# A change to a kernel

A Trainium2 kernel in Tile. Each change is traced through the code before it is run; then its result is given, and at the end why.

## The inputs

From the reference program:

~~~python
D_MODEL = 1024
BATCH = 1
SEQ = 256
DEPTH = 2
N_A_LAYERS = (DEPTH + 1) // 2
N_B_LAYERS = DEPTH - N_A_LAYERS
HEAD_DIM = 64
N_HEADS = D_MODEL // HEAD_DIM
N_KV = 4
GQA_R = N_HEADS // N_KV
KV_DIM = N_KV * HEAD_DIM
NUM_BUCKETS = 32
MAX_DISTANCE = 2048
CMP_BLOCK = 32
CMP_STRIDE = 16
CMP_HIDDEN = 256
SEL_BLOCK = 64
SEL_TOPN = 8
SEL_Q_CHUNK = 16
FORCE_BONUS = 100.0
WIN = 256
BAND_BLOCK = 128
DILATIONS = ((128, 1), (512, 4), (2048, 16))
N_DIL = len(DILATIONS)
FFN_HIDDEN = -(-8 * D_MODEL // (3 * 256)) * 256
RMS_EPS = 1e-6
NEG_INF = -1e30
A_IN_DIM = D_MODEL + 6 * KV_DIM + 3 * N_HEADS
B_Q_DIM = N_DIL * D_MODEL
SHARED_KV_DIM = N_DIL * 2 * KV_DIM
DEPTH_2 = 1
CHUNK = 64
Q_BLOCK = 128
A_HEADS = 8
A_HEAD_DIM = 64
A_WIDTH = A_HEADS * A_HEAD_DIM
IDX_HEADS = 4
IDX_DIM = 64
TOPK_MAX = 256
REL_BUCKETS = 32
REL_MAX_DIST = 128
SSM_GROUPS = 16
SSM_GROUP_CH = 16
SSM_WIDTH = SSM_GROUPS * SSM_GROUP_CH
SSM_STATE = 64
DT_MIN = 0.001
DT_MAX = 0.1
MEM_TOKENS = 256
def setup_inputs(seed=0):
    out = dict(first_inputs(seed))
    for name, value in second_inputs(seed + 1).items():
        if name != "x":
            out[name + "_2"] = value
    return out
def setup_inputs(seed=0):
    import zlib
    import numpy as np
    out = dict(_drawn_inputs(seed))
    spreads = {}
    factors = {'a_b_gate': 2.858,
     'a_pe_k': 4.849,
     'kv_norm': 2.996,
     'ffn1_norm_2': 4.311,
     'mix_norm_2': 3.569,
     'a_q_gain_2': 8.0,
     'a_k_gain_2': 8.0,
     'ssm_lambda_re_2': 64.0,
     'ssm_lambda_im_2': 27.008,
     'ssm_log_dt_2': 29.76,
     'ssm_b_re_2': 38.496,
     'ssm_b_im_2': 37.824,
     'ssm_c_re_2': 39.936,
     'ssm_c_im_2': 36.856,
     'mem_norm_2': 8.0,
     'm_q_gain_2': 8.0,
     'm_k_gain_2': 8.0,
     'ffn2_norm_2': 7.12,
     'final_norm_2': 7.801,
     'rel_bias_2': 3.456}
    for name, (base, spread) in spreads.items():
        noise = np.random.default_rng([zlib.crc32(name.encode()), seed]).standard_normal(out[name].shape)
        drawn = base * np.exp(spread * noise) if base else spread * noise
        out[name] = __import__('jax').numpy.asarray(drawn.astype(out[name].dtype))
    for name, factor in factors.items():
        out[name] = (out[name] * factor).astype(out[name].dtype)
    return out
~~~

## The kernel

This version passes the check below. Parts that the changes do not touch are left out, as marked.

~~~python
import itertools
import math
from contextlib import ExitStack
import numpy as np
import concourse.bass as bass
import concourse.tile as tile
from concourse import mybir
from concourse.bass import ds, ts
F32 = mybir.dt.float32
F32R = mybir.dt.float32r
AF = mybir.ActivationFunctionType
ALU = mybir.AluOpType
AX = mybir.AxisListType
PSUM = bass.MemoryType.PSUM
P = 128
S = 256
D = 1024
KD = D // P
FF = 2816
KF = FF // P
EPS = 1e-6
BIG = 1e30
AHEAD = 400
BEHIND = 100
GAP = 20
WARM = 16
NU = 384
GAINS = [
    "norm_mix0", "norm_ffn0", "kv_norm", "norm_mix1", "norm_ffn1", "final_norm",
    "ffn1_norm_2", "mix_norm_2", "mem_norm_2", "ffn2_norm_2", "final_norm_2",
]
def _layout():
    off, n = {}, 0
    for g in GAINS:
        off[g] = n
        n += KD
    for name, w in (
        ("pe_k0", 16), ("pe_k1", 16), ("pe_v0", 16), ("pe_v1", 16),
# ... lines 39 to 46 left out
VOFF, NVEC = _layout()
NSOON = VOFF["lam_re"]
COFF = {}
# ... lines 50 to 53 left out
NCON = _n
def _bucket_causal(d):
    if d < 16:
        return d
    k = 0
    while k < 15 and d ** 16 >= 16 ** 16 * 2 ** (7 * (k + 1)):
        k += 1
    return 16 + k
def _bucket_both(r):
    n = abs(r)
    if n < 8:
        b = n
    else:
        k = 0
        while k < 7 and n * n >= 64 * 2 ** (k + 1):
            k += 1
        b = 8 + k
    return b + (16 if r > 0 else 0)
def _shape_consts():
    con = np.zeros((P, NCON), np.float32)
# ... lines 74 to 96 left out
def blocks(t):
    return t.rearrange("p (b q) -> p b q", b=2)
def flipped(t):
    return blocks(t)[:, :, ::-1]
class Builder:
    def __init__(self, ctx, tc, A):
# ... lines 103 to 105 left out
        self.cpool = e(tc.tile_pool(name="const", bufs=1))
        self.xpool = e(tc.tile_pool(name="xres", bufs=1))
        self.pad(e(tc.tile_pool(name="pad0", bufs=1)), 192)
        self.xs_pool = e(tc.tile_pool(name="xsplit", bufs=2))
        self.pad(e(tc.tile_pool(name="pad1", bufs=1)), 320)
        self.raw = e(tc.tile_pool(name="raw", bufs=4))
        self.wsp = e(tc.tile_pool(name="wsplit", bufs=4))
        self.tmp = e(tc.tile_pool(name="tmp", bufs=2))
        self.pad(e(tc.tile_pool(name="pad2", bufs=1)), 320)
        self.mm = e(tc.tile_pool(name="mm", bufs=2, space=PSUM))
        self.sc = e(tc.tile_pool(name="sc", bufs=2, space=PSUM))
        self.tr = e(tc.tile_pool(name="tr", bufs=2, space=PSUM))
        self.ov = e(tc.tile_pool(name="ov", bufs=2, space=PSUM))
# ... lines 119 to 121 left out
        self.vec = self.cpool.tile([P, NSOON], F32, name="vec")
        self.gains = self.cpool.tile([P, KD * len(GAINS)], F32, name="gains")
        nc.scalar.dma_start(self.gains, A["vec"][:, :KD * len(GAINS)])
        self.con = self.cpool.tile([P, NCON], F32, name="con")
        self.ident = self.con[:, COFF["ident"]:COFF["ident"] + P]
        self.ones = self.cpool.tile([P, P], F32, name="ones")
        nc.vector.memset(self.ones, 1.0)
        self.mhalf = self.cpool.tile([P, 16], F32, name="mhalf")
        nc.gpsimd.memset(self.mhalf, -0.5)
        for _ in range(WARM):
            nc.tensor.matmul(self.bank("mm")[:, :P], self.ones, self.ones, start=True, stop=True)
    def rest(self):
        self.nc.sync.dma_start(self.con, self.A["con"])
        self.nc.sync.dma_start(self.vec, self.A["vec"][:, :NSOON])
    def pad(self, pool, nbytes):
        self.nc.gpsimd.memset(pool.tile([P, nbytes // 4], F32, name="pad"), 0.0)
    def n(self, s):
        self.uid += 1
        return f"{s}_{self.uid}"
    def v(self, name, w):
        o = VOFF[name]
        return self.vec[:, o:o + w] if o < NSOON else self.vec2[:, o - NSOON:o - NSOON + w]
    def load(self, w, r0, kb, c0, cols, dst=None):
        nc = self.nc
        t = self.raw.tile([P, 8 * 256], F32, tag="raw", name=self.n("raw"))
        v = t[:, :kb * cols].rearrange("p (k c) -> p k c", c=cols)
        nc.sync.dma_start(v, w[r0:r0 + kb * P, c0:c0 + cols].rearrange("(k p) c -> p k c", p=P))
        return v
    def split(self, v, kb, cols):
        nc = self.nc
        h = self.wsp.tile([P, 1024], F32R, tag="wh", name=self.n("wh"))
        l = self.wsp.tile([P, 1024], F32R, tag="wl", name=self.n("wl"))
        hv = h[:, :kb * cols].rearrange("p (k c) -> p k c", c=cols)
        lv = l[:, :kb * cols].rearrange("p (k c) -> p k c", c=cols)
        nc.scalar.activation(hv, v, AF.Copy)
        nc.vector.tensor_tensor(lv, v, hv.bitcast(F32), ALU.subtract)
        return [(hv[:, k], lv[:, k]) for k in range(kb)]
    def units(self, w, K, c0, cols=256, step=8):
        kbs = [min(8, K // P - k) for k in range(0, K // P, 8)]
        raws, r0 = [], 0
        for kb in kbs:
            raws.append((self.load(w, r0, kb, c0, cols), kb))
            r0 += kb * P
        g = P
        while 2 * g <= cols and 2 * g * kbs[0] <= 1024:
            g *= 2
        for c in range(0, cols, g):
            hl = [u for v, kb in raws for k in range(0, kb, step) for u in self.split(v[:, k:min(k + step, kb), c:c + g], min(step, kb - k), g)]
            for i in range(0, g, P):
                yield [(h[:, i:i + P], l[:, i:i + P]) for h, l in hl]
    def ahead(self, units):
        first = next(units)
        return itertools.chain([first], units)
    def wide_units(self, w, K, c0, cols):
        res = []
        n = 1024 // cols
        for k0 in range(0, K // P, 2 * n):
            kb = min(2 * n, K // P - k0)
            v = self.load(w, k0 * P, kb, c0, cols)
            for k in range(0, kb, n):
                m = min(n, kb - k)
                res += self.split(v[:, k:k + m, :], m, cols)
        return res
    def mm3(self, ps, pairs):
        nc = self.nc
        n = len(pairs)
        for i, ((sh, sl), (mh, ml)) in enumerate(pairs):
            nc.tensor.matmul(ps, sh, mh, start=(i == 0), stop=False)
            nc.tensor.matmul(ps, sh, ml, start=False, stop=False)
            nc.tensor.matmul(ps, sl, mh, start=False, stop=(i == n - 1))
    def bank(self, tag):
        return getattr(self, tag).tile([P, 512], F32, tag=tag, name=self.n(tag))
    def take(self):
        tag = "mm"
        if self.wide:
            tag = ("mm", "sc", "tr", "mm", "sc", "tr", "ov")[self.turn % 7]
            self.turn += 1
        return self.bank(tag)
    def proj(self, unit, X):
        o = self.take()[:, :S]
        self.mm3(o, list(zip(unit, X)))
        return o
    def proj_tok(self, wide, X, tb, cols):
        o = self.take()[:, :cols]
        sl = slice(tb * P, tb * P + P)
        self.mm3(o, [((xh[:, sl], xl[:, sl]), w) for (xh, xl), w in zip(X, wide)])
        return o
    def split_act(self, src, name, k, pool=None, flip=False):
        nc = self.nc
        src = flipped(src) if flip else blocks(src)
        pool, pre = (pool, name) if pool else (self.xs_pool, "x")
        h = pool.tile([P, S], F32R, tag=f"{pre}h{k}", name=self.n(name + "h"))
        l = pool.tile([P, S], F32R, tag=f"{pre}l{k}", name=self.n(name + "l"))
        h3, l3 = blocks(h), blocks(l)
        nc.scalar.activation(h3, src, AF.Copy)
        nc.vector.tensor_tensor(l3, src, h3.bitcast(F32), ALU.subtract)
        return h, l
    def gain(self, name, k):
        return self.gains[:, VOFF[name] + k:VOFF[name] + k + 1]
    def gsplit(self, x, g, k):
        nc = self.nc
        h = self.xs_pool.tile([P, S], F32R, tag=f"xh{k}", name=self.n("xh"))
        l = self.xs_pool.tile([P, S], F32R, tag=f"xl{k}", name=self.n("xl"))
        nc.scalar.activation(h, x, AF.Copy, scale=g)
        nc.vector.scalar_tensor_tensor(l, x, g, h.bitcast(F32), ALU.mult, ALU.subtract)
        return h, l
    def sq_begin(self):
        return self.tmp.tile([P, 2, S], F32, tag="sqacc", name=self.n("sqacc"), bufs=1)
    def sq_add(self, acc, x, k, scale=1.0, split=False):
        nc = self.nc
        if k == 0:
            nc.scalar.activation(acc[:, 0], x, AF.Square, scale=scale)
        elif k == KD - 1 and split:
            nc.scalar.activation(acc[:, 1], x, AF.Square, scale=scale)
        else:
            s = self.tmp.tile([P, S], F32, tag="sq", name=self.n("sq"), bufs=3)
            nc.scalar.activation(s, x, AF.Square, scale=scale)
            nc.gpsimd.tensor_tensor(acc[:, 0], acc[:, 0], s, ALU.add)
    def sq_sum(self, ps, acc, split=False):
        n = 2 if split else 1
        for tb in range(2):
            with self.tc.high_priority(offset=0 if split else -(AHEAD + GAP) * tb):
                for i in range(n):
                    self.nc.tensor.matmul(ps[:, tb:tb + 1], acc[:, i, tb * P:tb * P + P], self.ones[:, 0:1], start=(i == 0), stop=(i == n - 1))
    def rms(self, ss, gap=0):
        nc = self.nc
        res = []
        for tb in range(2):
            with self.tc.high_priority(offset=-gap * tb):
                v = self.tmp.tile([P, 1], F32, tag=f"rv{tb}", name=self.n("rv"))
                nc.vector.tensor_scalar(v, ss[:, tb:tb + 1], 1.0 / D, EPS, ALU.mult, ALU.add)
                r = self.tmp.tile([P, 1], F32, tag=f"rr{tb}", name=self.n("rr"), bufs=4)
                nc.gpsimd.tensor_tensor(r, v, self.mhalf[:, 0:1], ALU.pow)
                res.append(r)
        return res
    def rows(self, r):
        ps = self.bank("ov")[:, :S]
        for tb in range(2):
            self.row(ps, r, tb)
        return ps
    def row(self, ps, r, tb):
        self.nc.tensor.matmul(ps[:, tb * P:tb * P + P], r[tb].to_broadcast([P, P]), self.ident, start=True, stop=True)
    def rows_kept(self, r, more=0):
        R = self.tmp.tile([P, S], F32, tag="R", name=self.n("R"))
        ps = self.bank("ov")[:, :S]
        for tb in range(2):
            with self.tc.high_priority(offset=-(GAP + more) * tb):
                self.row(ps, r, tb)
                self.nc.vector.tensor_copy(R[:, tb * P:tb * P + P], ps[:, tb * P:tb * P + P])
        return R
    def rstd(self, acc, split=False):
        ps = self.bank("ov")
        self.sq_sum(ps, acc, split)
        r = self.rms(ps[:, 0:2], 0 if split else AHEAD + GAP)
        return self.rows_kept(r), r
    def norm_all(self, xs, gains, split=False):
        acc = self.sq_begin()
        X = [[] for _ in gains]
        with self.tc.high_priority(offset=AHEAD):
            for k in range(KD):
                for i, g in enumerate(gains):
                    X[i].append(self.gsplit(xs[k], self.gain(g, k), k))
            for k in range(KD):
                self.sq_add(acc, xs[k], k, split=split)
            R, r = self.rstd(acc, split)
        return X, R, r
    def norm_twice(self, pool, xs, first, second):
        nc = self.nc
        gg = pool.tile([P, KD], F32, name="gg")
        o1, o2 = VOFF[first], VOFF[second]
        nc.vector.tensor_tensor(gg, self.gains[:, o1:o1 + KD], self.gains[:, o2:o2 + KD], ALU.mult)
        acc, acc2 = self.sq_begin(), pool.tile([P, 2, S], F32, name="sqacc2")
        X = []
        with self.tc.high_priority(offset=AHEAD):
            for k in range(KD):
                X.append(self.gsplit(xs[k], gg[:, k:k + 1], k))
                self.sq_add(acc, xs[k], k)
                self.sq_add(acc2, xs[k], k, self.gain(first, k))
            ps = self.bank("ov")
            self.sq_sum(ps, acc)
            self.sq_sum(ps[:, 2:4], acc2)
            ss2 = pool.tile([P, 2], F32, name="ss2")
            nc.vector.tensor_copy(ss2, ps[:, 2:4])
            r1 = self.rms(ps[:, 0:2])
            for _ in range(2):
                for tb in range(2):
                    nc.vector.tensor_tensor(ss2[:, tb:tb + 1], ss2[:, tb:tb + 1], r1[tb], ALU.mult)
            r2 = self.rms(ss2)
            for tb in range(2):
                nc.vector.tensor_tensor(r2[tb], r2[tb], r1[tb], ALU.mult)
            R = self.rows_kept(r2, AHEAD)
        ps = self.bank("ov")[:, :S]
        for tb in range(2):
            with self.tc.high_priority(offset=-(4 + 2 * tb) * GAP):
                self.row(ps, r1, tb)
        self.scale(xs, first, ps)
        return X, R
    def ffn(self, xs, gain, w_up, w_down, factor, between=None, after=None, skew=0, split=False, end=None):
        nc, tc = self.nc, self.tc
        with tc.tile_pool(name=self.n("hid"), bufs=1) as hp:
            if skew:
                self.pad(hp, skew)
            if after:
                X, R = self.norm_twice(hp, xs, after, gain)
            else:
                (X,), R, _ = self.norm_all(xs, [gain], split)
            H = []
            self.hid = hp
            for mp in range(KF // 2):
                if mp in (2, 4) and between:
                    between(mp)
                ua = self.units(w_up, D, mp * 256)
                ub = self.units(w_up, D, FF + mp * 256)
                for c in range(2):
                    k = 2 * mp + c
                    pa = self.proj(next(ua), X)
                    pb = self.proj(next(ub), X)
                    a = hp.tile([P, S], F32, tag="fa", name=self.n("fa"), bufs=2)
                    nc.vector.tensor_tensor(a, pa, R, ALU.mult)
                    b = hp.tile([P, S], F32, tag="fb", name=self.n("fb"), bufs=2)
                    nc.vector.tensor_tensor(b, pb, R, ALU.mult)
                    nc.scalar.activation(a, a, AF.Silu)
                    nc.vector.tensor_tensor(b, a, b, ALU.mult)
                    h = hp.tile([P, S], F32R, name=self.n("hh"), tag=f"hh{k}")
                    l = hp.tile([P, S], F32R, name=self.n("hl"), tag=f"hl{k}")
                    nc.scalar.activation(h, b, AF.Copy)
                    nc.vector.tensor_tensor(l, b, h.bitcast(F32), ALU.subtract)
                    H.append((h, l))
            self.out_proj(xs, w_down, FF, H, factor)
            return end and end()
    def out_proj(self, xs, w, K, X, factor):
        nc = self.nc
        for mp in range(4):
            for c, u in enumerate(self.units(w, K, mp * 256)):
                ps = self.proj(u, X)
                m = 2 * mp + c
                nc.vector.scalar_tensor_tensor(xs[m], ps, float(factor), xs[m], ALU.mult, ALU.add)
    def bias_rows(self):
        nc, A = self.nc, self.A
        self.u1 = nc.dram_tensor("u1_scratch", (4, 16, NU), F32, kind="Internal").ap()
        self.u2 = nc.dram_tensor("u2_scratch", (8, NU), F32, kind="Internal").ap()
        with self.tc.tile_pool(name="biasb", bufs=1) as bp:
            oh = bp.tile([32, 2 * NU], F32, name="oh")
            nc.sync.dma_start(oh, A["oh"])
            um = bp.tile([16, 4 * NU], F32, name="um")
            nc.sync.dma_start(um, A["um"])
            rbt = bp.tile([32, 24], F32, name="rbt")
            nc.sync.dma_start(rbt[:, 0:16], A["rel_bias"])
            nc.sync.dma_start(rbt[:, 16:24], A["rel_bias_2"])
            ps = self.bank("tr")
            nc.tensor.matmul(ps[:16, :NU], rbt[:, 0:16], oh[:, :NU], start=True, stop=True)
            u = bp.tile([16, 4, NU], F32, name="u1")
            for s in range(4):
                nc.vector.scalar_tensor_tensor(u[:, s], ps[:16, :NU], -1.0, um[:, s * NU:(s + 1) * NU], ALU.mult, ALU.add)
            nc.scalar.dma_start(self.u1.rearrange("s h i -> h s i"), u)
            ps2 = self.bank("tr")
            nc.tensor.matmul(ps2[:8, :NU], rbt[:, 16:24], oh[:, NU:], start=True, stop=True)
            u2 = bp.tile([8, NU], F32, name="u2")
            nc.vector.tensor_scalar(u2, ps2[:8, :NU], -1.0, None, ALU.mult)
            nc.scalar.dma_start(self.u2, u2)
    def bias_tile(self, pool, u, row0, heads, tag, bufs):
        t = pool.tile([P, heads, S], F32, tag=tag, name=self.n("bt"), bufs=bufs)
        src = bass.AP(u.tensor, row0 * NU, [[1, P], [NU, heads], [1, S]])
        self.nc.sync.dma_start(t, src)
        return t
    def pv_transposed(self, pt_pool, Pm, i, width=384, bufs=4):
        nc = self.nc
        ps = self.bank("tr")
        nc.tensor.transpose(ps[:, 0:128], Pm[:, 0:128], self.ident)
        nc.tensor.transpose(ps[:, 128:256], Pm[:, 128:256], self.ident)
        nc.tensor.transpose(ps[:, 256:384], Pm[:, 256:384], self.ident)
        pt = pt_pool.tile([P, width], F32, tag="pt", name=self.n("pt"), bufs=bufs)[:, :384]
        if i % 4 == 3:
            nc.vector.tensor_copy(pt, ps[:, :384])
        else:
            nc.scalar.activation(pt, ps[:, :384], AF.Copy)
        return pt
    def pv_mm(self, O, i, V, pt, start, stop):
        nc = self.nc
        o = O[64 * i:64 * i + 64]
        nc.tensor.matmul(o[:, 0:256], V[0], pt[:, 0:256], start=start, stop=False, skip_group_check=True)
        nc.tensor.matmul(o[:, 128:256], V[1], pt[:, 256:384], start=False, stop=stop, skip_group_check=True)
    def pv_pair(self, O, V, pts, start, stop):
        nc = self.nc
        for kb, (q0, q1, c0) in enumerate(((0, 256, 0), (128, 256, 256))):
            for i, pt in enumerate(pts):
                nc.tensor.matmul(O[64 * i:64 * i + 64, q0:q1], V[kb], pt[:, c0:c0 + q1 - q0], start=(start and kb == 0), stop=(stop and kb == 1), skip_group_check=True)
    def evac_k(self, dst, ps, R):
        self.nc.vector.tensor_tensor(dst, ps, R, ALU.mult)
    def key_parts(self, pool, ps, R, dst):
        nc = self.nc
        t = pool.tile([P, S], F32, tag="kt", name=self.n("kt"), bufs=2)
        nc.vector.tensor_tensor(t, ps, R, ALU.mult)
        t = blocks(t)
        for gp in range(2):
            h, o = slice(64 * gp, 64 * gp + 64), slice(64 - 64 * gp, 128 - 64 * gp)
            H, L = dst(gp)
            nc.scalar.activation(H[h], t[h], AF.Copy)
            nc.vector.tensor_tensor(L[h], t[h], H[h].bitcast(F32), ALU.subtract)
            nc.scalar.activation(H[o], t[h], AF.Copy)
            nc.gpsimd.tensor_tensor(L[o], t[h], H[h].bitcast(F32), ALU.subtract)
    def query_parts(self, pool, ps, Rn, tags):
        nc = self.nc
        t = pool.tile([P, S], F32, tag="kt", name=self.n("qt"), bufs=2)
        nc.vector.tensor_tensor(flipped(t), blocks(ps), blocks(Rn), ALU.mult)
        res = []
        for i, tag in enumerate(tags):
            h, o = slice(64 * i, 64 * i + 64), slice(64 - 64 * i, 128 - 64 * i)
            q = pool.tile([P, S], F32R, name=self.n("q"), tag=tag, bufs=1)
            nc.scalar.activation(q[h], t[h], AF.Copy)
            nc.vector.tensor_tensor(q[o], t[h], q[h].bitcast(F32), ALU.subtract)
            res.append(q)
        return res
    def nsa(self, xs, first):
        nc, tc, A = self.nc, self.tc, self.A
        w = A["a_w_in"]
        ukc = itertools.chain(*first)
        (X,), R, r = self.norm_all(xs, ["norm_mix0"], True)
        with tc.high_priority(offset=-BEHIND):
            self.bias_rows()
        with ExitStack() as es:
            ap = es.enter_context(tc.tile_pool(name="nsa", bufs=1))
            Rn = ap.tile([P, S], F32, name="Rn")
            nc.scalar.activation(Rn, R, AF.Copy, scale=-0.125)
            KH = [ap.tile([P, 2, 2, P], F32R, name=f"KH{g}") for g in range(4)]
            KL = [ap.tile([P, 2, 2, P], F32R, name=f"KL{g}") for g in range(4)]
            Kc = ap.tile([P, 4, 32], F32, name="Kcmp")
            nc.gpsimd.memset(Kc, 0.0)
            Vc = ap.tile([P, 4, 4, 64], F32, name="Vc")
            Vs = ap.tile([P, 2, 2, S], F32, name="Vsw")
            G = ap.tile([P, 2, 48], F32, name="gates")
            Gv = G.rearrange("p t (h b) -> p t h b", b=3)
            cm = self.con[:, COFF["cmask"]:COFF["cmask"] + 64].rearrange("p (t n) -> p t n", t=2)
            zos = [ap.tile([P, 2, 4, 32], F32, name=f"zo{i}") for i in range(2)]
            for zo in zos:
                nc.gpsimd.memset(zo, 0.0)
            cp = es.enter_context(tc.tile_pool(name="cmp", bufs=1))
            QP = {g: [] for g in range(4)}
            uq = {}
            def queries(k):
                g, j = divmod(k, 2)
                if j == 0:
                    uq[g] = self.units(w, D, g * 256)
                QP[g] += self.query_parts(ap, self.proj(next(uq[g]), X), Rn, [f"q{g % 2}_{2 * j + i}" for i in range(2)])
            def keys(br, units):
                for mt, u in enumerate(units):
                    self.key_parts(ap, self.proj(u, X), R, lambda gp: (KH[2 * mt + gp][:, :, br], KL[2 * mt + gp][:, :, br]))
            blks, kcs = [], []
            def windows(wi, units):
                nm = "kv"[wi]
                if wi == 0:
                    kcs.append(cp.tile([P, 2, 2, S], F32, name="kcv", tag="kcv"))
                kc = kcs[0][:, wi]
                for mt, u in enumerate(units):
                    self.evac_k(kc[:, mt, :], self.proj(u, X), R)
                blk = cp.tile([P, 16, 60], F32, name="blk" + nm)
                blks.append(blk)
                for gp in range(2):
                    for j2 in range(2):
                        pe = self.v(f"pe_{nm}{j2}", 16)[64 * gp:64 * gp + 64]
                        for half in range(2):
                            src = kc[64 * gp:64 * gp + 64, :, 16 * half:16 * half + 240]
                            src = src.rearrange("p m (n c j) -> p j c m n", c=8, j=2)[:, j2]
                            dst = blk[64 * j2:64 * j2 + 64, 8 * half:8 * half + 8, 30 * gp:30 * gp + 30]
                            dst = dst.rearrange("p c (m n) -> p c m n", m=2)
                            pb = pe[:, 8 * half:8 * half + 8].unsqueeze(2).unsqueeze(3).to_broadcast([64, 8, 2, 15])
                            (nc.vector if half else nc.gpsimd).tensor_tensor(dst, src, pb, ALU.add)
# ... lines 489 to 502 left out
            def hidden(hb, half):
                w1 = [self.load(A["a_w1_" + nm], 1024 * half, 8, 0, 256) for nm in ("k", "v")]
                for c in range(8 * half, 8 * half + 8):
                    for i in range(2):
                        nc.tensor.matmul(hb[64 * i:64 * i + 60, :256], blks[i][:, c, :], w1[i][:, c % 8, :], start=(c == 0), stop=(c == 15), skip_group_check=True)
            def compression(hb):
                h1 = cp.tile([P, 256], F32, name="h1")
# ... lines 510 to 516 left out
                for nm in ("k", "v"):
                    w2[nm] = cp.tile([P, 2, 2, 64], F32, name="w2" + nm)
# ... lines 519 to 521 left out
                h1t = cp.tile([P, 2, 60], F32, name="h1t")
# ... lines 523 to 527 left out
                h1r = cp.tile([P, 2, 4, 4, 32], F32, name="h1r", tag="kcv")
# ... lines 529 to 544 left out
            O = []
            def begin(g):
                st = {"T": self.bias_tile(ap, self.u1, g * 4, 4, "T", 2), "P": {}}
                for nm in ("mst", "den"):
                    st[nm] = ap.tile([P, 4, 2, 2], F32, name=self.n(nm), tag=nm, bufs=2)
                return st
            def scores(g, st, j):
                T, mst, den = st["T"], st["mst"], st["den"]
                for hh in (2 * j, 2 * j + 1):
# ... lines 554 to 559 left out
                    for br in range(2):
                        z = ap.tile([P, 384], F32, name=self.n("z"), tag="z", bufs=12)
# ... lines 562 to 570 left out
            def compressed(g, st):
                T = st["T"]
                zc = ap.tile([P, 2, 4, 15], F32, name=self.n("zc"), tag="zc", bufs=2)
                nc.gpsimd.memset(zc[:, 0, :, 7:15], BIG)
                zo = zos[g % 2]
                bk = self.bank("ov")
                ps, zt = bk[:, 0:S], bk[:, S:2 * S]
                for hh in range(4):
                    nc.tensor.matmul(ps[32 * hh:32 * hh + 32], Kc[:, g], QP[g][hh].bitcast(F32), start=True, stop=True, tile_position=(0, 32 * hh))
                sc = ap.tile([P, S], F32, name=self.n("pc"), tag="pc", bufs=2)
# ... lines 581 to 586 left out
                mc = ap.tile([P, 2, 4], F32, name=self.n("mc"), tag="mc", bufs=2)
                nc.vector.tensor_reduce(mc, zc, AX.X, ALU.min)
                nc.gpsimd.tensor_tensor(zc, mc.unsqueeze(3).to_broadcast([P, 2, 4, 15]), zc, ALU.subtract)
                nc.scalar.activation(zc, zc, AF.Exp)
                nc.gpsimd.tensor_tensor(zc, zc, cm[:, :, 0:15].unsqueeze(2).to_broadcast([P, 2, 4, 15]), ALU.mult)
                nc.vector.tensor_reduce(mc, zc, AX.X, ALU.add)
                nc.vector.tensor_scalar(mc, mc, 1e-30, None, ALU.max)
                nc.vector.reciprocal(mc, mc)
                nc.vector.tensor_tensor(mc, mc, Gv[:, :, 4 * g:4 * g + 4, 0], ALU.mult)
                nc.gpsimd.tensor_tensor(zo[:, :, :, 0:15], zc, mc.unsqueeze(3).to_broadcast([P, 2, 4, 15]), ALU.mult)
                for qb in range(2):
                    nc.tensor.transpose(ps[:, qb * P:qb * P + P], zo[:, qb].rearrange("p h n -> p (h n)"), self.ident)
                pc = ap.tile([P, S], F32, name=self.n("pc"), tag="pc", bufs=2)
                nc.vector.tensor_copy(pc, ps)
                st["pc"] = pc
            def values(g, st, j):
                den = st["den"][:, 2 * j:2 * j + 2]
                nc.vector.reciprocal(den, den)
                nc.vector.tensor_tensor(den, den, Gv[:, :, 4 * g + 2 * j:4 * g + 2 * j + 2, 1:3].rearrange("p t h b -> p h b t"), ALU.mult)
                Op = self.bank("ov")[:, :S]
                ptss = []
                for br in range(2):
                    pts = []
                    for i in range(2):
                        z = st["P"][2 * j + i, br]
                        nc.vector.tensor_scalar(z[:, 0:128], z[:, 0:128], den[:, i, br, 0:1], None, ALU.mult)
                        nc.vector.tensor_scalar(z[:, 128:384], z[:, 128:384], den[:, i, br, 1:2], None, ALU.mult)
                        pts.append(self.pv_transposed(ap, z, br + 2 * i))
                    ptss.append(pts)
                for br in range(2):
                    self.pv_pair(Op, [Vs[:, br, tb, 64 * g:64 * g + 64] for tb in range(2)], ptss[br], br == 0, False)
                nc.tensor.matmul(Op, Vc[:, g, 2 * j:2 * j + 2, :].rearrange("p i d -> p (i d)"), st["pc"], start=False, stop=True, skip_group_check=True)
                O.append(self.split_act(Op, "o", 2 * g + j, flip=True))
            windows(0, ukc)
            windows(1, self.units(w, D, 1280))
            keys(0, self.units(w, D, 1536))
            queries(0)
            keys(1, self.units(w, D, 2048))
            self.wide = False
            st = [begin(0)]
            hb = self.bank("ov")
            values_in(1)
            scores(0, st[0], 0)
# ... lines 630 to 637 left out
            for k in range(8):
                g, j = divmod(k, 2)
                if k > 1:
                    if j == 0:
                        st.append(begin(g))
                    scores(g, st[g], j)
                if 1 < k < 7:
                    queries(k + 1)
                if k > 1 and j == 0:
                    compressed(g, st[g])
                if k:
# ... lines 649 to 652 left out
    def dilated(self, xs):
        nc, tc, A = self.nc, self.tc, self.A
        (XK, XQ), R, r = self.norm_all(xs, ["kv_norm", "norm_mix1"])
        with tc.tile_pool(name="dil", bufs=1) as ap:
            Rn = ap.tile([P, S], F32, name="Rn1")
            nc.scalar.activation(Rn, R, AF.Copy, scale=-0.125)
            KH = [[ap.tile([P, S], F32R, name=f"KH{d}{g}") for g in range(4)] for d in range(3)]
            KL = [[ap.tile([P, S], F32R, name=f"KL{d}{g}") for g in range(4)] for d in range(3)]
            V = ap.tile([P, 3, 2, S], F32, name="Vd")
            Q, O, Z = {}, [], {}
            def queries(g, d):
                for j, u in enumerate(self.units(A["b_w_q"], D, d * D + g * 256)):
                    for i, q in enumerate(self.query_parts(ap, self.proj(u, XQ), Rn, [f"q{g % 2}_{d}_{2 * j + i}" for i in range(2)])):
                        Q[d, 4 * g + 2 * j + i] = q
            T = {}
            def scores(h):
# ... lines 669 to 672 left out
                mst = ap.tile([P, 3, 2], F32, name=self.n("mst"), tag="mst", bufs=4)
                den = ap.tile([P, 2, 3], F32, name=self.n("den"), tag="den", bufs=4)
                rden = ap.tile([P, 2], F32, name=self.n("rden"), tag="rden", bufs=4)
                zs = []
                for d in range(3):
                    z = ap.tile([P, 384], F32, name=self.n("z"), tag="z", bufs=8)
# ... lines 679 to 696 left out
            def values(p):
# ... lines 698 to 700 left out
                def turned(d):
                    return [self.pv_transposed(ap, z[d], 0, bufs=6) for z in (z0, z1)]
# ... lines 703 to 709 left out
                Rd = ap.tile([P, S], F32, name=self.n("Rd"), tag="kt", bufs=2)
                nc.scalar.activation(Rd, ps, AF.Copy)
                o = ap.tile([P, S], F32, name=self.n("od"), tag="kt", bufs=2)
# ... lines 713 to 733 left out
    def final(self, xs, gain):
        nc = self.nc
        acc = self.sq_begin()
        pool = self.hid
        res = [pool.tile([P, S], F32, name=f"res{k}") for k in range(KD)]
        Rs = pool.tile([P, S], F32, name="Rs")
        v = pool.tile([P, 2], F32, name="fv")
        r = pool.tile([P, 2], F32, name="fr")
        with self.tc.high_priority(offset=AHEAD):
# ... lines 743 to 749 left out
            R = self.rows([r[:, 0:1], r[:, 1:2]])
# ... lines 751 to 755 left out
        return [(k, res[k]) for k in (*range(2, KD), 0, 1)]
    def scale(self, xs, gain, R):
        for k in range(KD):
            self.nc.vector.scalar_tensor_tensor(xs[k], xs[k], self.gain(gain, k), R, ALU.mult, ALU.mult)
    def exp_exact(self, pool, dst, x, n, tag):
        nc = self.nc
        xc = pool.tile([P, n], F32, name=self.n("ex"), tag=tag + "x")
        kf = pool.tile([P, n], F32, name=self.n("ek"), tag=tag + "k")
        p = pool.tile([P, n], F32, name=self.n("ep"), tag=tag + "p")
        bits = pool.tile([P, n], mybir.dt.int32, name=self.n("eb"), tag=tag + "b")
# ... lines 766 to 775 left out
    def s5_consts(self, pool):
        nc = self.nc
        t = {}
        def new(nm):
            t[nm] = pool.tile([P, 8], F32, name="s5" + nm)
            return t[nm]
        lr, li = self.v("lam_re", 8), self.v("lam_im", 8)
        V = nc.vector
# ... lines 784 to 818 left out
    def s5_prepare(self, keep):
        nc, tc = self.nc, self.tc
        V, G = nc.vector, nc.gpsimd
        self.rot = nc.dram_tensor("rot_scratch", (8, P, 2, S), F32, kind="Internal").ap()
        self.bt = nc.dram_tensor("bt_scratch", (2, 2, P, 512), F32, kind="Internal").ap()
        self.s5_mag = keep.tile([P, 8], F32, name="s5mag")
        self.s5_zc = keep.tile([P, 8, 3, 32], F32, name="s5zc")
        G.memset(self.s5_zc, 0.0)
        def vw(nm, a):
            return self.v(nm, 128)[:, 64 * a:64 * a + 64].rearrange("p (s c) -> p s c", c=16)
        with tc.tile_pool(name="s5pre", bufs=1) as pool:
            def new(nm, shape):
                return pool.tile(shape, F32, name=self.n(nm), tag=nm)
# ... lines 832 to 838 left out
            for a in range(2):
                sl = slice(4 * a, 4 * a + 4)
                Z = new("Z", [P, 2, 640])
# ... lines 842 to 858 left out
                CS = new("CS", [P, 4, 2, S])
# ... lines 860 to 867 left out
                L = 1
# ... lines 869 to 885 left out
    def s5(self, pool, ypool, us):
        nc = self.nc
        V, G = nc.vector, nc.gpsimd
        Y = []
        for a in range(2):
            BT = pool.tile([P, 2, 512], F32, name=self.n("BT"), tag="BT", bufs=1)
# ... lines 892 to 894 left out
            for b in range(4):
                s = 4 * a + b
                def new(nm):
                    return pool.tile([P, 2, S], F32, name=self.n(nm), tag=nm, bufs=2)
                CS = new("CSr")
# ... lines 900 to 920 left out
            y = pool.tile([P, S], F32, name=self.n("y"), tag="y", bufs=1)
# ... lines 922 to 926 left out
    def mem_norm(self, keep, mp):
        nc = self.nc
        if mp == 4:
            Rm, self.rm = self.rstd(self.accm)
            self.Rm = keep.tile([P, S], F32, name="Rm")
            nc.scalar.activation(self.Rm, Rm, AF.Copy)
            return
        acc = self.accm = keep.tile([P, 2, S], F32, name="accm")
        self.XM = []
        for k in range(KD):
            m = keep.tile([P, S], F32, name=self.n("mem"), tag="mem", bufs=2)
# ... lines 938 to 940 left out
    def mem_project(self, keep):
        nc, A = self.nc, self.A
        self.mk = []
        for i, u in enumerate(self.units(A["w_mem_kv_2"], D, 0)):
            x = keep.tile([P, S], F32, name=f"mk{i}", tag="mem", bufs=2)
            nc.vector.tensor_tensor(x, self.proj(u, self.XM), self.Rm, ALU.mult)
            self.mk.append(x)
        wv = self.wide_units(A["w_mem_kv_2"], D, 256, 256)
        self.MV = keep.tile([P, 2, S], F32, name="MV")
        for tb in range(2):
            ps = self.proj_tok(wv, self.XM, tb, 256)
            nc.vector.tensor_scalar(self.MV[:, tb, :], ps, self.rm[tb], None, ALU.mult)
    def mem_keys(self, keep):
        nc = self.nc
        self.KM = KM = keep.tile([P, 2, 2, S], F32, name="KM")
# ... lines 956 to 966 left out
    def head_ss(self, ps, col, x):
        nc = self.nc
        sq = self.tmp.tile([P, S], F32, tag="sq", name=self.n("sq"), bufs=3)
        nc.scalar.activation(sq, x, AF.Square)
        bo = self.con[:, COFF["bones"]:COFF["bones"] + 2]
        for tb in range(2):
            nc.tensor.matmul(ps[:, tb * 16 + col:tb * 16 + col + 2], sq[:, tb * P:tb * P + P], bo, start=True, stop=True)
    def head_rstd(self, pool, ps, n):
        nc = self.nc
        v = pool.tile([P, 2, n], F32, name=self.n("hv"), tag="hv", bufs=2)
        nc.vector.tensor_scalar(v, ps[:, 0:32].rearrange("p (t c) -> p t c", t=2)[:, :, :n], 1.0 / 64, EPS, ALU.mult, ALU.add)
        r = pool.tile([P, 2, n], F32, name=self.n("hr"), tag="hr", bufs=2)
        nc.gpsimd.tensor_tensor(r, v, self.mhalf[:, 0:1].unsqueeze(2).to_broadcast([P, 2, n]), ALU.pow)
        return r
    def head_rows(self, pool, r, col):
        nc = self.nc
        ps = self.bank("tr")
        for tb in range(2):
            b = pool.tile([P, 2, 64], F32, name=self.n("hb"), tag="hb", bufs=2)
            nc.vector.tensor_copy(b, r[:, tb, col:col + 2].unsqueeze(2).to_broadcast([P, 2, 64]))
            nc.tensor.matmul(ps[:, tb * P:tb * P + P], b.rearrange("p i d -> p (i d)"), self.ident, start=True, stop=True)
        return ps[:, :S]
    def mixer(self, xs):
        nc, tc, A = self.nc, self.tc, self.A
        V, G = nc.vector, nc.gpsimd
        w = A["w_in_2"]
        (X,), R, _ = self.norm_all(xs, ["mix_norm_2"])
        with ExitStack() as es:
            mp = es.enter_context(tc.tile_pool(name="mix", bufs=1))
            def new(nm, shape, pool=mp):
                return pool.tile(shape, F32, name=self.n(nm), tag=nm)
            def evac(nm, u, pool=mp, view=blocks):
                x = new(nm, [P, S], pool)
                V.tensor_tensor(view(x), blocks(self.proj(u, X)), blocks(R), ALU.mult)
                return x
            s5 = ExitStack()
            sp = s5.enter_context(tc.tile_pool(name="s5", bufs=1))
# ... lines 1004 to 1007 left out
            KI = new("KI", [P, 2, S])
# ... lines 1009 to 1012 left out
            wf = self.tmp.tile([P, S], F32, tag="sq", name="wf", bufs=3)
# ... lines 1014 to 1019 left out
            VA = new("VA", [P, 2, 64])
# ... lines 1021 to 1035 left out
            KA = new("KA", [P, 2, S])
# ... lines 1037 to 1052 left out
            KM, MV = self.KM, self.MV
            with s5:
                Y = self.s5(sp, mp, us)
            def gate(j):
                for c in range(2 * j, 2 * j + 2):
                    for u in self.units(w, D, 1476 + c * 256):
                        gt = mp.tile([P, S], F32, name=self.n("sg"), tag="sg", bufs=24)
                        V.tensor_tensor(gt, self.proj(u, X), R, ALU.mult)
                        nc.scalar.activation(gt, gt, AF.Tanh, scale=0.5)
                        yield gt
# ... lines 1063 to 1065 left out
            ap = es.enter_context(tc.tile_pool(name="att2", bufs=1))
            OA, OM = [], []
            for p in range(2):
                Op = self.bank("ov")[:, :S]
                st = ap.tile([P, 2, 2, 2], F32, name=self.n("stm"), tag="stm", bufs=2)
                zs = [ap.tile([P, 512], F32, name=self.n("zm"), tag="z", bufs=4) for _ in range(2)]
# ... lines 1072 to 1079 left out
                for i in range(2):
# ... lines 1081 to 1087 left out
                    pt = ap.tile([P, 512], F32, tag="pt", name=self.n("ptm"), bufs=4)
# ... lines 1089 to 1095 left out
            pen = ap.tile([P, 384], F32, name="pen")
            sco = ap.tile([P, 384], F32, name="sco")
# ... lines 1098 to 1100 left out
            for qb in range(2):
                nk = 128 * (qb + 1)
                s_ = sco[:, 128 * qb:128 * qb + nk]
                for p in range(2):
                    ps = self.bank("sc")
                    nc.tensor.matmul(ps[:, :2 * nk], qi[p][:, qb * P:qb * P + P], KI[:, :, 0:nk], start=True, stop=True)
                    rel = ap.tile([P, 512], F32, name=self.n("rel"), tag="rel", bufs=2)
# ... lines 1108 to 1110 left out
                m8 = ap.tile([P, 8], F32, name=self.n("m8"), tag="m8", bufs=2)
# ... lines 1112 to 1115 left out
            for p in range(4):
                Op = self.bank("ov")[:, :S]
                st = ap.tile([P, 2, 4], F32, name=self.n("st"), tag="st", bufs=3)
                zs = [ap.tile([P, 512], F32, name=self.n("z"), tag="z", bufs=4) for _ in range(2)]
                T2 = self.bias_tile(ap, self.u2, 2 * p, 2, "T2", 2)
                bp = ap.tile([P, 2, 384], F32, name=self.n("bp"), tag="bp", bufs=1)
# ... lines 1122 to 1133 left out
                for i in range(2):
                    z = zs[i]
                    V.tensor_scalar(z[:, 0:128], z[:, 0:128], st[:, 1, 2 * i:2 * i + 1], None, ALU.mult)
                    V.tensor_scalar(z[:, 128:384], z[:, 128:384], st[:, 1, 2 * i + 1:2 * i + 2], None, ALU.mult)
                    pts.append(self.pv_transposed(ap, z, i, 512))
                self.pv_pair(Op, [VA[:, tb, :] for tb in range(2)], pts, True, True)
                OA.append(self.split_act(Op, "oa", p, flip=True))
            G0 = [gt for j in range(2) for gt in gate(j)]
            M = []
            for m4 in range(0, KD, 4):
                uga = self.units(A["w_glu_2"], 256, m4 * P, 512)
                ugb = self.units(A["w_glu_2"], 256, D + m4 * P, 512)
                for gt in G1[m4:m4 + 4]:
                    pb = self.proj(next(ugb), Y)
                    sb = mp.tile([P, S], F32, name=self.n("sb"), tag="sb", bufs=2)
                    nc.scalar.activation(sb, pb, AF.Tanh, scale=0.5)
                    pa = self.proj(next(uga), Y)
                    V.scalar_tensor_tensor(sb, sb, 1.0, pa, ALU.add, ALU.mult)
                    G.tensor_tensor(gt, gt, sb, ALU.mult)
                    M.append(gt)
            for m4 in range(0, KD, 4):
                uo = self.units(A["w_o_m_2"], 256, m4 * P, 512)
                for i, gt in enumerate(G2[m4:m4 + 4]):
                    V.scalar_tensor_tensor(gt, gt, 1.0, self.proj(next(uo), OM), ALU.add, ALU.mult)
                    G.tensor_tensor(M[m4 + i], M[m4 + i], gt, ALU.add)
            MX = []
            for m4 in range(0, KD, 4):
                for i, u in enumerate(self.units(A["w_o_a_2"], 512, m4 * P, 512)):
                    m, gt = m4 + i, G0[m4 + i]
                    V.scalar_tensor_tensor(gt, gt, 1.0, self.proj(u, OA), ALU.add, ALU.mult)
                    G.tensor_tensor(M[m], M[m], gt, ALU.add)
                    MX.append(self.split_act(M[m], "mg", m))
            self.wide = True
            self.out_proj(xs, A["w_out_2"], D, MX, 0.5)
STAGES = ["nsa", "ffn0", "dil", "ffn1", "fin1", "ffn1_2", "mix", "ffn2_2", "fin2"]
def body(tc, A, out, stages=None):
    stages = stages or STAGES
    with ExitStack() as ctx:
        b = Builder(ctx, tc, A)
        nc = b.nc
        xs, first = [], []
        for k in range(KD):
            x = b.xpool.tile([P, S], F32, name=f"x{k}")
            (nc.scalar if k % 2 else nc.sync).dma_start(x, A["xT"][k * P:(k + 1) * P, :])
            xs.append(x)
            if k % 4 == 3 and "nsa" in stages:
                first.append(b.ahead(b.units(A["a_w_in"], D, 1024 + P * (k // 4), P, 4)))
        b.rest()
        if "nsa" not in stages:
            b.bias_rows()
        late = None
        for s in stages:
            if s in ("ffn1", "fin1", "ffn1_2", "mix") and late is None:
                late = ctx.enter_context(tc.tile_pool(name="late", bufs=1))
            if s == "nsa":
                b.nsa(xs, first)
            elif s == "ffn0":
                b.ffn(xs, "norm_ffn0", A["ffn_w_up0"], A["ffn_w_down0"], 1.0)
            elif s == "dil":
                b.dilated(xs)
            elif s == "ffn1":
                b.ffn(xs, "norm_ffn1", A["ffn_w_up1"], A["ffn_w_down1"], 1.0, lambda mp: b.mem_norm(late, mp), skew=352)
            elif s == "fin1" and "ffn1_2" not in stages:
                b.final(xs, "final_norm")
            elif s == "ffn1_2":
                def between(mp):
                    if mp == 2:
                        b.mem_project(late)
                        return
                    b.vec2 = b.hid.tile([P, 640], F32, name="vec2")[:, :NVEC - NSOON]
                    nc.sync.dma_start(b.vec2, A["vec"][:, NSOON:])
                    b.mem_keys(late)
                    b.s5_prepare(late)
                b.ffn(xs, "ffn1_norm_2", A["ffn1_w_in_2"], A["ffn1_w_out_2"], 0.5, between, "final_norm" if "fin1" in stages else None, skew=288)
            elif s == "mix":
                b.mixer(xs)
            elif s == "ffn2_2":
                def end():
                    order = b.final(xs, "final_norm_2")
                    for i, (k, x) in enumerate(order):
                        (nc.scalar if i % 2 else nc.sync).dma_start(out[k * P:(k + 1) * P, :], x)
                b.ffn(xs, "ffn2_norm_2", A["ffn2_w_in_2"], A["ffn2_w_out_2"], 0.5, skew=352, split=True, end=end)
            elif s == "fin2":
                pass
def _pack(I):
    f = np.float32
    def cols(v):
        return np.ascontiguousarray(np.asarray(v, f).reshape(-1, P).T)
    A = {}
    vec = np.zeros((P, NVEC), f)
    def put(name, a):
        vec[:, VOFF[name]:VOFF[name] + a.shape[1]] = a
    src = {
        "norm_mix0": I["norm_mix"][0], "norm_mix1": I["norm_mix"][1],
        "norm_ffn0": I["norm_ffn"][0], "norm_ffn1": I["norm_ffn"][1],
        "kv_norm": I["kv_norm"], "final_norm": I["final_norm"],
# ... lines 1230 to 1248 left out
    def states(a):
        return np.ascontiguousarray(np.asarray(a, f).reshape(8, P, 16).transpose(1, 0, 2).reshape(P, 128))
# ... lines 1251 to 1268 left out
def kernel(**inputs):
# ... lines 1270 to 1274 left out
    for name, a in arrays.items():
        A[name] = nc.dram_tensor(f"in_{name}_dram", a.shape, mybir.dt.from_np(a.dtype), kind="ExternalInput").ap()
        feed[f"in_{name}_dram"] = a
    out = nc.dram_tensor("out_0_dram", (D, S), F32, kind="ExternalOutput").ap()
# ... lines 1279 to 1283 left out
~~~

## The check

Each version is built for the chip and then run in the instruction-level simulator with its race detector on. The run must end, and the outputs must be finite and agree with the reference within bounds. A version can fail by a data race, a semaphore race, a deadlock, NaN or inf, wrong values, a read of memory that it has not written, or a refusal by the build. The simulator fills memory that was never written with NaN and refuses most reads of bytes that still belong to an earlier tile. Tile gives a tile its slot at its first write; tiles of one tag take their slots in the order in which the code first writes them, while other ready work may be reordered; a deadlock over slots is found when the kernel is built. The race detector takes semaphore waits and drains, with what follows from them, as order. Queue order serves between TensorE's matmuls and transposes, except in the row-tile case below; on another engine it does not order a compute instruction's write after an earlier compute instruction's read, whatever the distance. It also counts as data races, when nothing orders them, two engines on one PSUM bank and 32-partition quadrant, reads included; two matmuls from different row tiles of one tiling mode into one bank and quadrant; and two Pool instructions in which different Q7 cores both read or both write the same 16 partitions, the cores being counted from each operand's start partition. A wait on an engine's compute instruction covers its earlier compute instructions. Most reads of SBUF or PSUM bytes last written under another tensor's name are refused, padding included.

## Change 1, to the kernel above

~~~diff
--- before.py
+++ after.py
@@ -21,7 +21,7 @@
 EPS = 1e-6
 BIG = 1e30
 AHEAD = 400
-BEHIND = 100
+BEHIND = 400
 GAP = 20
 WARM = 16
 NU = 384
@@ -227,8 +227,14 @@
         return h, l
     def sq_begin(self):
         return self.tmp.tile([P, 2, S], F32, tag="sqacc", name=self.n("sqacc"), bufs=1)
-    def sq_add(self, acc, x, k, scale=1.0, split=False):
-        nc = self.nc
+    def sq_add(self, acc, x, k, scale=1.0, split=False, pool=False):
+        nc = self.nc
+        if pool:
+            s = acc[:, min(k, 1)]
+            nc.gpsimd.tensor_tensor(s, x, x, ALU.mult)
+            if 0 < k < KD - 1:
+                nc.gpsimd.tensor_tensor(acc[:, 0], acc[:, 0], s, ALU.add)
+            return
         if k == 0:
             nc.scalar.activation(acc[:, 0], x, AF.Square, scale=scale)
         elif k == KD - 1 and split:
@@ -274,7 +280,7 @@
         self.sq_sum(ps, acc, split)
         r = self.rms(ps[:, 0:2], 0 if split else AHEAD + GAP)
         return self.rows_kept(r), r
-    def norm_all(self, xs, gains, split=False):
+    def norm_all(self, xs, gains, split=False, pool=False):
         acc = self.sq_begin()
         X = [[] for _ in gains]
         with self.tc.high_priority(offset=AHEAD):
@@ -282,7 +288,7 @@
                 for i, g in enumerate(gains):
                     X[i].append(self.gsplit(xs[k], self.gain(g, k), k))
             for k in range(KD):
-                self.sq_add(acc, xs[k], k, split=split)
+                self.sq_add(acc, xs[k], k, split=split, pool=pool)
             R, r = self.rstd(acc, split)
         return X, R, r
     def norm_twice(self, pool, xs, first, second):
@@ -436,7 +442,7 @@
         nc, tc, A = self.nc, self.tc, self.A
         w = A["a_w_in"]
         ukc = itertools.chain(*first)
-        (X,), R, r = self.norm_all(xs, ["norm_mix0"], True)
+        (X,), R, r = self.norm_all(xs, ["norm_mix0"], True, True)
         with tc.high_priority(offset=-BEHIND):
             self.bias_rows()
         with ExitStack() as es:
@@ -617,8 +623,10 @@
                     self.pv_pair(Op, [Vs[:, br, tb, 64 * g:64 * g + 64] for tb in range(2)], ptss[br], br == 0, False)
                 nc.tensor.matmul(Op, Vc[:, g, 2 * j:2 * j + 2, :].rearrange("p i d -> p (i d)"), st["pc"], start=False, stop=True, skip_group_check=True)
                 O.append(self.split_act(Op, "o", 2 * g + j, flip=True))
+            uv = itertools.chain(*[self.ahead(self.units(w, D, 1280 + P * i, P)) for i in range(2)])
+            self.rest()
             windows(0, ukc)
-            windows(1, self.units(w, D, 1280))
+            windows(1, uv)
             keys(0, self.units(w, D, 1536))
             queries(0)
             keys(1, self.units(w, D, 2048))
@@ -1178,7 +1186,6 @@
             xs.append(x)
             if k % 4 == 3 and "nsa" in stages:
                 first.append(b.ahead(b.units(A["a_w_in"], D, 1024 + P * (k // 4), P, 4)))
-        b.rest()
         if "nsa" not in stages:
             b.bias_rows()
         late = None
~~~

### Trace

1. The hunks, in the diff's order.
 - `BEHIND` goes from 100 to 400: the scheduling priority of `bias_rows`.
 - `sq_add` gains `pool`: squares on GpSimd, touching `acc[:, 0]` and `acc[:, 1]` (tag `sqacc`, [P, 2, 256] F32), with no `sq` tile.
 - `norm_all` gains `pool` and hands it on.
 - `nsa` calls `norm_all(xs, ["norm_mix0"], True, True)`.
 - After the nested functions of `nsa`, `uv` is built from two `ahead` generators (tags `raw`, `wh`, `wl`), and `self.rest()` is called just before `windows(0, ukc)`.
 - `windows(1, uv)` replaces `windows(1, self.units(w, D, 1280))`.
 - `b.rest()` is removed from `body`. It wrote `self.con` and `self.vec`.

2. `BEHIND`. `bias_rows` reads `oh`, `um` and `rbt`, which it loads itself, and writes `u1` and `u2`. A larger negative offset alters its place in the heap, not its dependencies. Nothing in it names `con` or `vec`. No fault comes from this constant alone.

3. The Pool sum by hand.
 - k=0: `s = acc[:, 0]`, which becomes x0².
 - k=1: `s = acc[:, 1]` becomes x1², then `acc[:, 0] += s`.
 - k=4: the same; x4² overwrites `acc[:, 1]` and is added.
 - k=7: `s = acc[:, 1]` becomes x7², and `0 < k < KD - 1` is false, so nothing is added.
 - `sq_sum` with `split=True` has n=2 and sums `acc[:, 0]` (x0..x6) and `acc[:, 1]` (x7). All eight squares are counted once.

4. Is the Pool work legal and ordered? `xs[k]` and `acc` are F32 in SBUF, so the PSUM ban on GpSimd is not touched. Every operand spans partitions 0 to 127 from the same start, so each Q7 core reads and writes its own 16 partitions; the Trainium skill's GPSIMD page concerns reads of partitions that a different core wrote. The overwrite of `acc[:, 1]` at k+1 after the read at k is a WAR on one tile, which Tile tracks. `scale` is ignored on the pool path, and this caller leaves it at 1.0. This hunk closes.

5. Are the `uv` columns right? The old call had c0=1280, cols=256: two units at 1280 and 1408. The new call has 1280 + 128·i with cols=128: the same two units. For cols=128, kb=8 and `g` stays 128 because 2·128·8 = 2048 exceeds 1024. With step 8 there is one split of 8·128 = 1024 columns, which exactly fits the [P, 1024] tiles.

6. Do the slots of `wh` lock up? Each entry of `first` used step 4, so it made two splits; two entries hold all four `wh` slots and all four `wl` slots. The readers of those are the matmuls of `windows(0, ukc)`, written after the two `uv` splits. The fifth and sixth first writes of `wh` therefore need some of those matmuls to have finished.
 Do the matmuls need anything from `uv`? They read `ukc`'s splits and `X`, and write a PSUM bank from `take`. They need no newer `wh` tile, so other ready work can run past the waiting split. The raw tiles come to two for `first` and two for `uv`, four in all, equal to `bufs=4`. No cycle shows here.

7. Now the moved `rest`. It holds the printed writers of `self.con` and `self.vec`: `self.nc.sync.dma_start(self.con, self.A["con"])` and the DMA to `self.vec`. Which readers precede its new place?
 - `self.v("pe_k0", 16)` is read inside `windows`, after `rest`. Closed.
 - `cm` is only a slice expression when it is made; its uses are in `compressed`, later.
 - `self.gains` has its own DMA in `__init__`, so `gsplit` is served.
 - `self.ones` and `self.mhalf` are memset in `__init__`.

8. One name is left: `self.ident = self.con[:, COFF["ident"]:COFF["ident"] + P]`. Who reads it before `windows(0, ukc)`? `nsa` calls `norm_all` near its top. That calls `self.rstd(acc, split)`, which returns `self.rows_kept(r), r`. `rows_kept` calls `self.row(ps, r, tb)` for tb=0 and 1, and `row` issues `nc.tensor.matmul(..., r[tb].to_broadcast([P, P]), self.ident, start=True, stop=True)`. Both matmuls stream 128 columns of `con` as the moving operand.

9. Could a printed line fill `con` first? In `__init__` the lines after the `con` tile is made are all printed up to the warm-up matmuls, and those use `self.ones`; none writes `con`. `body` loads `xT` and builds `first`, which touches `raw` and `wsp`. No other write appears before `norm_all`. The gaps in `nsa` lie inside nested functions called later, or in its own body after the calls of `windows`.

10. Could Tile move the DMA ahead of the read? Dependencies are recorded as instructions are traced. The matmul is traced first, so the later DMA into `con` is a write after that read and has to follow it. The priority offsets cannot reverse this edge. `con` also takes its slot at its first write, which is that same later DMA, so the identity matmul names a tile with no contents at all. In the old order `b.rest()` in `body` came before `nsa`, which made this a read after write.

11. Weighing. The Pool squares, the priority and the `uv` slots close. The read of `self.ident` in `row` before `rest` writes `con` happens on every schedule. It is expected to be met as a read of memory never written; the NaN spreading through `R` would only be its consequence. A builder that stops on the slotless tile, by refusal or by deadlock, is the lesser possibility. The forecast is G.

Verdict before the run: it reads memory that it has not written, or goes out of bounds (chance of passing: 3 in 100).

### Result

The version read memory that it had not written, or went out of bounds.

~~~text
RuntimeError: Attempt to read data for sbuf tensor con_103 (id: 11) accessed memory that's uninitialized
~~~

## Trying a fix

Step 8 found this fault. The message's `con_103` is the tile named `con`, read uninitialized through `self.ident` in `row`. The moved `self.rest()` set it off. A repair can trace con's DMA before `norm_all`; `vec` can wait. Without the `nsa` stage, `rest` is never called, a related slip mended too.

~~~diff
--- before.py
+++ after.py
@@ -132,5 +132,4 @@
             nc.tensor.matmul(self.bank("mm")[:, :P], self.ones, self.ones, start=True, stop=True)
     def rest(self):
-        self.nc.sync.dma_start(self.con, self.A["con"])
         self.nc.sync.dma_start(self.vec, self.A["vec"][:, :NSOON])
     def pad(self, pool, nbytes):
@@ -1187,5 +1186,7 @@
             if k % 4 == 3 and "nsa" in stages:
                 first.append(b.ahead(b.units(A["a_w_in"], D, 1024 + P * (k // 4), P, 4)))
+        nc.sync.dma_start(b.con, A["con"])
         if "nsa" not in stages:
+            b.rest()
             b.bias_rows()
         late = None
~~~

The DMA into `con` is traced before `b.nsa`, so both identity matmuls depend on it. The `vec` load stays behind the `uv` loads and before its first printed reader in `windows`. No tile or byte is added, and `uv` keeps its place and slots. The remaining risk is a fault hidden by the first: the Pool sums or their reuse of `acc[:, 1]`, or a left-out reader of `vec`. Passing is likely. Chance of passing: 86 in 100.

The patched version passed the check.

The run confirms that tracing con's DMA before the stages cures the fault; the patched version was not run on a chip. The Pool squares, `BEHIND` and the `uv` splits passed only together, so none is proven alone. The patch gives up con's load behind the `uv` loads; `vec` keeps that place. The same DMA at the top of `nsa` would also serve this path. The added `b.rest()` for a run without `nsa` was likely not exercised, since `STAGES` holds `nsa`.

## Why change 1 failed

The rule comes from the way Tile records dependencies, in the order traced: a load orders a read only if it is traced before it. A load traced later becomes a write after that read, and no priority offset brings it forward. Before the change, `b.rest()` in `body` stood ahead of every stage, which protected the identity matmuls in `row`.

A chip would be harmed too, though not run there: by the code the matmul would multiply by whatever those SBUF bytes held, and `R`, which scales the keys, the values in `windows` and, through `Rn`, the queries, would be garbage.

The trace in hindsight. The forecast was right. Step 8 decided it by following `norm_all` to `row` and `self.ident`; steps 9 and 10 closed the two escapes, another writer and a reordering.

Recounted: the eight squares of step 3 are each counted once; the two `first` entries make four splits against four `wh` slots; 8·128 = 1024 fills a split tile; four `raw` tiles meet four slots.

Step 6 left the slot question at "No cycle shows here". The message is a read failing at run time, so the build had finished without a slot deadlock, and the patched version leaves `uv` where the change put it and passes. It also keeps the call `self.norm_all(xs, ["norm_mix0"], True, True)` and the changed `sq_add`, so its run includes the Pool squares of steps 3 and 4 and bears them out. The verdict used no left-out line.

To carry over. When a load is moved later in a Tile kernel, list every alias of the loaded tile, such as `self.ident` for `con`, and follow the helpers called before the new place for a read of the tile, by its own name or through one of them.
